# A change to a kernel

A Trainium2 kernel in raw Bass. Each change is traced through the code before it is run; then its result is given, and at the end why.

## The inputs

From the reference program:

~~~python
D_MODEL = 1024
BATCH = 1
SEQ = 256
DEPTH = 2
GRID_W = 64
CTX_LEN = 256
N_MOD = 6
EPS = 1e-6
D_CONV = D_MODEL // 2
CONV_WIDTH = 31
D_POOL = D_MODEL // 2
POOL_WINDOWS = (2, 4, 8, 16)
POOL_GROUP = D_POOL // len(POOL_WINDOWS)
EVEN_IN = 2 * D_CONV + D_POOL
EVEN_MIX = D_CONV + D_POOL
MLA_HEADS = 4
Q_LORA = D_MODEL // 4
KV_LORA = D_MODEL // 8
QK_NOPE = 128
QK_ROPE = 64
V_HEAD = 128
DIFF_HEADS = 4
DIFF_QK = 64
DIFF_V = 128
DIFF_QK_COLS = DIFF_HEADS * 2 * DIFF_QK
Q_COLS = Q_LORA + DIFF_QK_COLS
KV_COLS = KV_LORA + QK_ROPE + DIFF_QK_COLS + DIFF_HEADS * DIFF_V
ODD_IN = Q_COLS + KV_COLS
ODD_MIX = MLA_HEADS * V_HEAD + DIFF_HEADS * DIFF_V
MLA_SCALE = (QK_NOPE + QK_ROPE) ** -0.5
DIFF_SCALE = DIFF_QK ** -0.5
ROPE_BASE = 10000.0
Q_BLOCK = 128
N_EXPERTS = 32
N_GROUPS = 8
EXPERTS_PER_GROUP = N_EXPERTS // N_GROUPS
TOP_K = 2
D_EXPERT = 256
N_EVEN = (DEPTH + 1) // 2
N_ODD = DEPTH // 2
kernel_name = "hybrid_conv_pool_mla_diffattn_moe_dit"
~~~

The reference program's inputs, by name, type and shape:

~~~text
x: float32 [1, 256, 1024]
c: float32 [1, 1024]
ctx: float32 [1, 256, 1024]
c_ctx: float32 [1024]
mod_w: float32 [2, 1024, 6144]
mod_b: float32 [2, 6144]
norm_g: float32 [2, 2, 1024]
even_w_in: float32 [1, 1024, 1536]
conv_dw_w: float32 [1, 31, 512]
conv_dw_b: float32 [1, 512]
conv_ln_g: float32 [1, 512]
conv_ln_b: float32 [1, 512]
pool_w: float32 [1, 4, 128, 128]
pool_scale: float32 [1, 512]
even_w_out: float32 [1, 1024, 1024]
odd_w_in: float32 [1, 1024, 1984]
mla_g_cq: float32 [1, 256]
mla_w_uq: float32 [1, 256, 768]
mla_g_ckv: float32 [1, 128]
mla_w_ukv: float32 [1, 128, 1024]
qk_g_mla: float32 [1, 2, 192]
qk_g_diff: float32 [1, 2, 64]
diff_lambda: float32 [1, 4, 64]
diff_sub_g: float32 [1, 128]
odd_w_out: float32 [1, 1024, 1024]
router_w: float32 [1024, 32]
router_b: float32 [32]
moe_w_gate: float32 [2, 32, 1024, 256]
moe_w_up: float32 [2, 32, 1024, 256]
moe_w_down: float32 [2, 32, 256, 1024]
~~~

## The kernel

This version passes the check below. Parts that the changes do not touch are left out, as marked.

~~~python
from contextlib import ExitStack
import math
import numpy as np
import concourse.bass as bass
from concourse import mybir
P = 128
D = 1024
KC = D // P
NT = 4
HALF = 256
TOK = 512
N_MOD = 6
# ... lines 13 to 21 left out
ST = 64
NOROW = 1024
# ... lines 24 to 31 left out
AX = mybir.AxisListType
# ... lines 33 to 126 left out
def generator_kernel(nc, a, out):
    STREAM = stream_plan()
    where = {u: n for n, u in enumerate(STREAM)}
    PLACES = slot_plan(STREAM)
    with ExitStack() as ctx:
# ... lines 132 to 134 left out
        def sem(name):
            if name not in sems:
                sems[name] = ctx.enter_context(nc.semaphore(name))
            return sems[name]
# ... lines 139 to 146 left out
        X = sb("X", [P, NT, D])
        ring = sb("ring", [P, RING, 4096])
        hT = sb("hT", [P, KC, TOK])
        B = sb("B", [P, 4096])
        GB = sb("GB", [P, 2, D])
# ... lines 152 to 154 left out
        WORK = sb("WORK", [P, 8576])
        small = sb("small", [P, 860])
        smalli = sb("smalli", [P, 72], U32)
        bank = [ctx.enter_context(nc.psum_tensor(f"bank{i}", [P, 512], F32)) for i in range(8)]
        h2d = nc.dram_tensor("h2_rows", (TOK, D), F32, kind="Internal").ap()
        xa = nc.dram_tensor("x_old", (TOK, D), F32, kind="Internal").ap()
        xb = nc.dram_tensor("x_new", (TOK, D), F32, kind="Internal").ap()
        HALVES = "t (h c) -> (t h) c"
        def C(name, lo=0, hi=None):
            s, e = CONST[name]
            return cst[:, s + lo:(e if hi is None else s + hi)]
        ident = C("ident")
        used = [0]
        def cut(n):
            used[0] += n
            return small[:, used[0] - n:used[0]]
        ss = cut(4)
        rstd = cut(4)
        XS = B[:, :].rearrange("p (i d) -> p i d", i=NT)
        mixT = B[:, :].rearrange("p (m t) -> p m t", m=8)
        def flat(n):
            at = PLACES[n][0]
            if at == WORK_SLOT:
                return WORK[:, 4480:8576]
            if at == X_SLOT:
                return X[:, :, :].rearrange("p i d -> p (i d)")
# ... lines 181 to 186 left out
        def passed(eng):
            eng.sem_inc(sem("passed"), 1)
# ... lines 189 to 207 left out
            return whole(n, a["down_pack"][L, e])
        def routing(L):
            nt, c, over, ntile = moe_plan(L)
# ... lines 211 to 217 stand in the diff
            used[0] = base
            return r
        ITEMS = ([("ckv", t, 0) for t in range(4)] + [("ql", t, 0) for t in (2, 3)]
# ... lines 221 to 225 left out
        wk = WORK
        big = wk[:, 0:1024]
        onehot = wk[:, 1024:1536]
        brhs = wk[:, 1536:1536 + 4 * 110]
# ... lines 230 to 236 left out
        XG = [hw[0:ST, 1024 * i:1024 * i + 1024] for i in (0, 1)]
# ... lines 238 to 261 left out
        def freed(n):
# ... lines 263 to 269 left out
            if u[0] == "oin":
                return "proj_mm", 1 + max(i for i, it in enumerate(ITEMS) if it[0] == u[1])
# ... lines 272 to 367 left out
        def attention_pe(pe):
# ... lines 369 to 401 left out
            def turn_o(i):
# ... lines 403 to 407 left out
                pe.transpose(bank[6][:, 0:P], OR[i % 2], ident).then_inc(sem("o_turned"), 1)
# ... lines 409 to 417 left out
        def attention_scalar(act, mod_copy):
# ... lines 419 to 443 left out
            for i, (kind, t, p) in enumerate(ITEMS):
# ... lines 445 to 452 left out
                if kind == "vd":
                    act.wait_ge(sem("xs"), 12)
# ... lines 455 to 483 left out
            def o_squares(i):
# ... lines 485 to 488 left out
                act.activation(OR[j], bank[5][:, 0:P], ACT.Square, accum_out=oss[:, j:j + 1]).then_inc(sem("o_squares"), 1)
# ... lines 490 to 503 left out
        def moe_scalar(act, L, gate_rows, experts):
            nt, c, over, ntile = moe_plan(L)
# ... lines 506 to 509 left out
            for i in range(2 * nt):
                act.wait_ge(sem("h2_turned"), 8 * L + i + 1)
                act.activation(B[:, 512 * i:512 * i + 512], bank[3 + i % 2][:, :], ACT.Copy).then_inc(sem("h2_rows"), 1)
# ... lines 513 to 521 left out
        def bump(eng, names):
            for name, n in names:
                eng.sem_inc(sem(name), n)
        def overflow_count(eng, L):
            eng.wait_ge(sem("slots_ready"), L + 1)
# ... lines 527 to 541 left out
        def overflow_pe(pe, L):
            n = overflow_count(pe, L)
            with pe.If(n > 0):
                pe.wait_ge(sem("y_used_0"), GROUPS * (L + 1))
                for name in ("over_gu", "over_down"):
                    pe.sem_inc(sem(f"{name}{L}"), 1)
# ... lines 548 to 579 left out
        def overflow_vector(dve, L):
            c = moe_plan(L)[1]
            n = overflow_count(dve, L)
            with dve.If(n > 0):
                steps = (4, 3)[L]
                dve.sem_inc(sem(f"over_he{L}"), 1)
                dve.sem_inc(sem(f"over_rows{L}"), 1)
                with dve.Fori(0, n) as j:
# ... lines 588 to 597 left out
                    if L == 0:
                        gate = YO[0]
                        dve.scalar_tensor_tensor(out=gate, in0=GM[1], scalar=msk[:, bass.ds(j + 8 * c, 1)], in1=GM[0],
                                                 op0=ALU.mult, op1=ALU.add).then_inc(sem(f"over_t1{L}"), 1)
# ... lines 602 to 604 left out
                    dve.tensor_tensor(YO[0], YO[0], XR[0], ALU.add).then_inc(sem(f"over_rows{L}"), 1)
# ... lines 606 to 621 left out
        def overflow_pool(pool, L, n):
            c = moe_plan(L)[1]
            with pool.If(n > 0):
                with pool.Fori(0, n) as j:
                    pool.tensor_copy(smalli[:, 34:35], smalli[:, bass.ds(j + (4 + 8 * c), 1)])
                    pool.tensor_copy(smalli[:, 35:36], smalli[:, bass.ds(j + (48 + 8 * c), 1)]).then_inc(sem(f"over_index{L}"), 1)
# ... lines 628 to 631 left out
                    grp = pool.value_load(smalli[0:1, bass.ds(j + 26, 1)], min_val=0, max_val=GROUPS - 1)
# ... lines 633 to 651 left out
        def nth(tag):
            return ("a0", "m0", "a1", "m1").index(tag)
        def gates_before(tag):
            return {"a0": 0, "m0": 4, "a1": 6, "m1": 8}[tag]
        def x_tiles(tag):
            return (2, 3) if tag == "m1" else (0, 1, 2, 3)
        def norm_of(tag):
            return int(tag[1]), int(tag[0] == "m"), 3 * int(tag[0] == "m")
        def stream_cols(tag):
            return [(1, 0, 256)] if tag == "m1" else [(0, 0, 256), (1, 256, 512)]
        @block.sync
        def _(sp):
            def load(n, pairs):
                at, before, last = PLACES[n]
                if last is not None:
                    s, v = freed(last)
                    if s in ("gu_done", "down_done"):
                        expert_slot_freed(sp, STREAM[last][1], s, v)
                    else:
                        sp.wait_ge(sem(s), v)
                elif at == WORK_SLOT:
                    save_rows(STREAM[n][1])
                elif at == X_SLOT:
                    L = STREAM[n][1]
                    sp.wait_ge(sem("x_saved"), (64, 96)[L])
                    sp.wait_ge(sem("xs"), (8, 14)[L])
# ... lines 678 to 684 stand in the diff
            sp.dma_start(rows[0:96, 0, :], a["mod_b"].rearrange("i (v p) -> (i v) p", p=P)).then_inc(sem("rows_in"), 16)
            sp.dma_start(rows[0:124, 1, :], a["conv_dw_w"][0].rearrange("t (c p) -> (t c) p", p=P)).then_inc(sem("rows_in"), 16)
            for n, u in enumerate(STREAM):
                if n == 1:
                    sp.wait_ge(sem("rows_in"), 16 * 14)
                if n in (3, 4):
                    tokens = a[("ctx", "x")[n - 3]][0].rearrange("(i p) d -> i p d", p=P)
                    for i in range(2):
                        sp.dma_start(X[:, 2 * (n - 3) + i, :], tokens[i]).then_inc(sem("x_in"), 16)
                if u == ('oin', 'ckv'):
                    sp.wait_ge(sem("moe_done"), 1)
                    for t in range(NT):
                        sp.dma_start(X[:, t, :], xb[t * P:(t + 1) * P, :]).then_inc(sem(f"x_back_{t // 2}"), 16)
                load(n, load_sources(u) if u[0] not in ("gu", "down") else expert_sources(u[1], u[2], n, u[0]))
            sp.wait_ge(sem("x_saved"), 96)
        @block.tensor
        def _(pe):
            pe.wait_ge(sem("rows_in"), 16 * 14)
            pe.wait_ge(sem("const_in"), 16)
            pe.transpose(bank[7][:, 0:128], rows[:, 0, :], ident)
            pe.transpose(bank[7][:, 128:252], rows[0:124, 1, :], ident[0:124, 0:124])
            pe.transpose(bank[7][:, 256:294], rows[0:NROWS3, 2, :], ident[0:NROWS3, 0:NROWS3]).then_inc(sem("par_turned"), 1)
# ... lines 707 to 719 left out
            def mod_turn(i):
# ... lines 721 to 723 left out
                for c in range(4):
                    mm = pe.matmul(bank[7][:, 4 * c:4 * c + 4], MR[:, i % 2, c * P:(c + 1) * P], C("sel"), start=True, stop=True)
# ... lines 726 to 729 left out
            def turn_x(tag, tiles):
                for i in range(len(tiles) // 2):
                    pe.wait_ge(sem("xs"), 4 * nth(tag) + 2 * i + 2)
                    for k in range(KC):
                        u = KC * i + k
                        if u >= 4:
                            pe.wait_ge(sem(f"ht_{k % 2}"), 8 * nth(tag) + u // 2 - 1)
                        for j in range(2):
                            mm = pe.transpose(bank[u % 4][:, j * P:(j + 1) * P], XS[:, tiles[2 * i + j], k * P:(k + 1) * P], ident)
                        mm.then_inc(sem("turned"), 1)
            def gates(tag, L, v, streams, banks):
                n = 0
                for s in streams:
                    for h in range(2):
                        if n >= 2:
                            pe.wait_ge(sem("gate_rows"), gates_before(tag) + n - 1)
                        for c in range(4):
                            mm = pe.matmul(bank[banks[n % 2]][:, c * P:(c + 1) * P],
                                           mods[:, L, v, 4 * h + c, s:s + 1].to_broadcast([P, P]), ident, start=True, stop=True)
                        mm.then_inc(sem("gate_mms"), 1)
                        n += 1
            def moe_gates(L, banks):
                for n, col in enumerate((mods[:, 0, 5, :, 0:1], gdiff.unsqueeze(2)) if L == 0 else (mods[:, 1, 5, :, 1:2],)):
                    for c in range(4):
                        for h in range(2):
                            k = 4 * h + c
                            mm = pe.matmul(bank[banks[n]][ST * h:ST * h + ST, c * P:(c + 1) * P], col[:, k, :].to_broadcast([P, ST]), ident,
                                           start=True, stop=True)
                    mm.then_inc(sem("gate_mms"), 1)
            def project_out(L, lhs, tiles, first=0, between=None):
                for h in range(2):
# ... lines 761 to 763 left out
                    for j, t in enumerate(tiles):
                        i = h * len(tiles) + j
# ... lines 766 to 772 left out
            def route(L):
                nt, c, over, ntile = moe_plan(L)
                for i in range(2):
                    pe.wait_ge(sem(f"ht_{i}"), 8 * nth(f"m{L}") + (8, 4)[L])
# ... lines 777 to 781 left out
                for t in range(nt):
                    mm = pe.matmul(bank[2][:, t * 32:t * 32 + 32], MR[:, 0, t * P:(t + 1) * P], C("sel32"), start=True, stop=True)
                mm.then_inc(sem("logits"), 1)
                def h_rows(tiles):
                    for t in tiles:
                        for h in range(2):
# ... lines 788 to 790 left out
                            for k in range(4):
                                mm = pe.transpose(bank[3 + i % 2][:, k * P:(k + 1) * P], hT[:, 4 * h + k, t * P:(t + 1) * P], ident)
                            mm.then_inc(sem("h2_turned"), 1)
# ... lines 794 to 805 stand in the diff
                for t in range(nt):
                    mm = pe.matmul(bank[6][:, 0:5 * ntile], onehot[:, t * P:(t + 1) * P],
                                   brhs[:, t * 5 * ntile:(t + 1) * 5 * ntile], start=t == 0, stop=t == nt - 1)
# ... lines 809 to 814 left out
            def experts(L):
                c = moe_plan(L)[1]
                G0, U0 = GROUPS * L, STEPS * L
                def turn_rows(g, s):
# ... lines 819 to 821 left out
                    elif g and c == 2:
                        pe.wait_ge(sem("hg_1"), G0 + g)
                    for k in range(KC):
                        mm = pe.transpose(bank[0][:, k * ST:(k + 1) * ST], XG[s][:, k * P:(k + 1) * P], ident[0:ST, 0:ST])
                    mm.then_inc(sem(f"hg_turned_{s}"), 1)
                def gate_up(u, s, middle=None):
# ... lines 828 to 835 left out
                    elif u:
                        pe.wait_ge(sem("he_1"), U0 + u)
                    dst = bank[7] if s else bank[1 + u % 2]
                    for k in range(KC):
                        if k == KC // 2 and middle:
                            middle()
                        for x in range(2):
                            mm = pe.matmul(dst[ST * x:ST * x + ST, :], HG[s][:, k, :], slot(units[x])[:, k, :], start=k == 0, stop=k == KC - 1)
                    mm.then_inc(sem(f"gu_done_{s}"), 1)
                def turn_hidden(u, s):
                    pe.wait_ge(sem(f"he_{s}"), U0 + u + 1)
                    for f in range(2):
                        mm = pe.transpose(bank[3 + s][:, f * P:(f + 1) * P], HE[s][:, f * P:(f + 1) * P], ident)
                    mm.then_inc(sem(f"he_turned_{s}"), 1)
                def down(u, s):
# ... lines 851 to 857 left out
                    for f in range(2):
                        for x in range(2):
                            for h in range(2):
                                mm = pe.matmul(bank[5 + s][ST * h:ST * h + ST, :], HET[s][:, f, ST * x:ST * x + ST],
# ... lines 862 to 871 left out
                pe.wait_ge(sem("slots_ready"), L + 1)
# ... lines 873 to 957 left out
            for m in range(4):
                if m == 0:
                    pe.wait_ge(sem("ln_rows"), 4)
                for t in range(NT):
                    mm = pe.transpose(bank[m][:, t * P:(t + 1) * P], LNS[:, t, m * P:(m + 1) * P], ident)
# ... lines 963 to 968 left out
            def layer1_mods(i):
                if i == 1:
                    mod_multiply(6)
                elif i == 2:
# ... lines 973 to 979 left out
            pe.wait_ge(sem("gate_rows"), gates_before("a1"))
            turn_x("m0", range(4))
# ... lines 982 to 985 left out
            turn_x("a1", range(4))
# ... lines 987 to 991 left out
            gates("a1", 1, 2, (1,), (4, 5))
# ... lines 993 to 995 left out
            turn_x("m1", (2, 3))
# ... lines 997 to 1000 left out
        def _(act):
# ... lines 1002 to 1007 left out
                act.dma_start(rows[r - 256:r - 256 + n, 2, :], src).then_inc(sem("rows_in"), 16)
            act.wait_ge(sem("par_ready"), 1)
            act.activation(csg[:, :], par[:, R_CCTX:R_CCTX + 16], ACT.Sigmoid).then_inc(sem("cs_sig"), 1)
# ... lines 1011 to 1019 stand in the diff
                                   accum_out=ss[:, t:t + 1]).then_inc(sem("ss"), 1)
            def mod_copy(i):
                act.wait_ge(sem("mod_mm"), i + 1)
                act.activation(MR[:, i % 2, :], bank[6][:, :], ACT.Copy).then_inc(sem("mod_rows"), 1)
            def mod_columns(i):
                L, v = MOD_PAIRS[i]
# ... lines 1026 to 1033 left out
            def hcols(tag):
                L, n, v = norm_of(tag)
                act.wait_ge(sem("gsc"), 2 * L + n + 1)
                for i, (s, lo, hi) in enumerate(stream_cols(tag)):
                    for k in range(0, KC, 2):
                        u = KC * i + k
                        act.wait_ge(sem("turned"), 16 * nth(tag) + u + 1)
# ... lines 1041 to 1050 left out
            def moe_gate_rows(L, banks):
                for n, b in enumerate(banks):
                    act.wait_ge(sem("gate_mms"), gates_before(f"m{L}") + n + 1)
                    act.activation(GM[n], bank[b][:, :], ACT.Copy).then_inc(sem("gate_rows"), 1)
            def experts(L):
# ... lines 1056 to 1070 left out
                act.wait_ge(sem("slots_ready"), L + 1)
# ... lines 1072 to 1147 left out
        def attention_vector(dve, link):
            tt, ts, red = dve.tensor_tensor, dve.tensor_scalar, dve.tensor_reduce
# ... lines 1150 to 1153 left out
            red(lam[:, 0:2], lamp.rearrange("p (a d) -> p a d", a=2), AX.X, ALU.add).then_inc(sem("lam_dots"), 1)
            ts(subs[:, 0:1], par[:, R_SUBG:R_SUBG + 1], 1.0 - LAM_INIT, None, ALU.mult).then_inc(sem("lam_dots"), 1)
# ... lines 1156 to 1182 left out
            def rows_of(i):
# ... lines 1184 to 1197 left out
                if kind == "kvm":
                    two = src[:, :].rearrange("p (h d) -> p h d", h=2)[:, :, 0:P]
                    tt(qn[:, 0:256].rearrange("p (h d) -> p h d", h=2), two, rb_, ALU.mult).then_inc(sem("item_dve"), 1)
                    tt(rt.rearrange("p (h d) -> p h d", h=2), KR[:, t, :].unsqueeze(1).to_broadcast([P, 2, 64]),
                       r.unsqueeze(2).to_broadcast([P, 2, 64]), ALU.mult).then_inc(sem("rows_done"), 1)
# ... lines 1203 to 1218 left out
                else:
                    dve.nop()
                    dve.sem_inc(sem("rows_done"), 1)
# ... lines 1222 to 1238 left out
            def maxima(i):
# ... lines 1240 to 1242 left out
                for m in range(1 + d):
                    ins = red(mx[:, o + m:o + m + 1], bank[o + m][:, :], AX.X, ALU.max)
                link(ins)
                ts(nb[:, o:o + 1 + d], mx[:, o:o + 1 + d], -(MLA_SCALE, DIFF_SCALE)[d], None, ALU.mult).then_inc(sem("max_done"), 1)
            def normalize(i):
# ... lines 1248 to 1251 left out
                if d:
                    link(ins)
                    tt(ri[:, u + 1:u + 2], ri[:, u + 1:u + 2], lam[:, 5:6], ALU.mult)
                    link(ts(EX[:, i % 2, 0, :], EX[:, i % 2, 0, :], ri[:, u:u + 1], None, ALU.mult))
                    ins = dve.scalar_tensor_tensor(out=EX[:, i % 2, 0, :], in0=EX[:, i % 2, 1, :], scalar=ri[:, u + 1:u + 2],
                                                   in1=EX[:, i % 2, 0, :], op0=ALU.mult, op1=ALU.add)
                ins.then_inc(sem("probs_ready"), 1)
            def output_rows(i):
# ... lines 1260 to 1268 left out
                ts(OR[i % 2], bank[5][:, 0:P], scale, None, ALU.mult).then_inc(sem("o_rows"), 1)
# ... lines 1270 to 1277 left out
        def _(dve):
            link = Chain(dve, "vector_chain")
            tt, ts, red = dve.tensor_tensor, dve.tensor_scalar, dve.tensor_reduce
# ... lines 1281 to 1293 left out
            def norm_scale(L, n):
                dve.wait_ge(sem("mod_cols"), 6 * L + (2 if n == 0 else 5))
                g = par[:, R_NORM + 16 * L + 8 * n:R_NORM + 16 * L + 8 * n + 8]
# ... lines 1297 to 1311 stand in the diff
                        ts(hT[:, k, lo:hi], bank[u % 4][:, 0:HALF], gsc[:, L, n, k, s:s + 1], mods[:, L, v, k, s:s + 1],
                           ALU.mult, ALU.add).then_inc(sem("ht_1"), 1)
            def add_out(L, streams):
                nj = 2 * len(streams)
                dve.wait_ge(sem("gate_rows"), gates_before(f"a{L}") + 2 * len(streams))
                for h in range(2):
                    for j in range(nj):
                        i = h * nj + j
                        dve.wait_ge(sem("out_mm"), 8 * L + i + 1)
# ... lines 1321 to 1326 stand in the diff
                dve.wait_ge(sem("scored"), L + 1)
                link(tt(r["biased"].rearrange("p (t e) -> p t e", t=nt), r["score"].rearrange("p (t e) -> p t e", t=nt),
                        brow[:, B_RB:B_RB + 32].unsqueeze(1).to_broadcast([P, nt, 32]), ALU.add))
# ... lines 1330 to 1332 left out
                m1, m2, m3 = (r["m12"][:, nt * 8 * i:nt * 8 * i + nt * 8] for i in range(3))
                tt(hi, b4[:, :, :, 0], b4[:, :, :, 1], ALU.max)
                link(tt(lo, b4[:, :, :, 0], b4[:, :, :, 1], ALU.min))
                tt(m1, hi[:, :, 0], hi[:, :, 1], ALU.max)
# ... lines 1337 to 1339 left out
                link(tt(r["gs"], m1, m2, ALU.add))
                v8 = lambda x: x.rearrange("p (t g) -> p t g", t=nt)
                over8 = lambda x: x.unsqueeze(2).to_broadcast([P, nt, 8])
                link(red(r["gm"], v8(r["gs"]), AX.X, ALU.max))
# ... lines 1344 to 1350 stand in the diff
                    link(tt(big[:, 0:nt * 32].rearrange("p (g e) -> p g e", e=4), src.rearrange("p (g e) -> p g e", e=4),
                            G.unsqueeze(2).to_broadcast([P, nt * 8, 4]), ALU.mult))
                    link(red(dst[:, 0:nt * 4].rearrange("p (t e) -> p t e", t=nt),
                             big[:, 0:nt * 32].rearrange("p (t g e) -> p t e g", t=nt, g=8), AX.X, ALU.add))
                s4 = r["sel4"][:, 0:nt * 4].rearrange("p (t e) -> p t e", t=nt)
                cmp_ = big[:, 0:nt * 16].rearrange("p (t e j) -> p t e j", t=nt, e=4)
                eq_ = big[:, 64:64 + nt * 16].rearrange("p (t e j) -> p t e j", t=nt, e=4)
                sj = s4.unsqueeze(2).to_broadcast([P, nt, 4, 4])
                se = s4.unsqueeze(3).to_broadcast([P, nt, 4, 4])
                tt(cmp_, sj, se, ALU.is_gt)
                link(tt(eq_, sj, se, ALU.is_equal))
                link(tt(eq_.rearrange("p t e j -> p t (e j)"), eq_.rearrange("p t e j -> p t (e j)"),
                        C("tie").unsqueeze(1).to_broadcast([P, nt, 16]), ALU.mult))
                link(tt(cmp_.rearrange("p t e j -> p (t e j)"), cmp_.rearrange("p t e j -> p (t e j)"), eq_.rearrange("p t e j -> p (t e j)"), ALU.add))
                w4 = r["w4"][:, 0:nt * 4]
                link(red(w4, cmp_.rearrange("p t e j -> p (t e) j"), AX.X, ALU.add))
                link(dve.scalar_tensor_tensor(out=w4, in0=w4, scalar=2.0, in1=r["sc1"][:, 0:nt * 4], op0=ALU.is_lt, op1=ALU.mult))
                w4t = w4.rearrange("p (t e) -> p t e", t=nt)
# ... lines 1369 to 1413 stand in the diff
                link(red(r["gov"][:, 0:over], big[:, 0:8 * over].rearrange("p (j g) -> p j g", g=8), AX.X, ALU.add))
# ... lines 1415 to 1427 stand in the diff
                def group_cols(g, s):
                    dve.wait_ge(sem(f"hg_turned_{s}"), G0 + g + 1)
                    dve.tensor_copy(HG[s].rearrange("p k s -> p (k s)"), bank[0][:, :]).then_inc(sem(f"hg_{s}"), 1)
# ... lines 1431 to 1438 left out
                def out_rows(g, s):
# ... lines 1440 to 1442 left out
                    if L == 0:
                        at, gate = c * g + s, YO[s]
                        link(dve.scalar_tensor_tensor(out=gate, in0=GM[1], scalar=msk[:, at:at + 1], in1=GM[0],
                                                      op0=ALU.mult, op1=ALU.add))
# ... lines 1447 to 1450 left out
                    dve.tensor_tensor(YO[s], YO[s], XR[s], ALU.add).then_inc(sem(f"y_rows_{s}"), 1)
# ... lines 1452 to 1482 left out
            norm_scale(0, 0)
            norm_rows("a0")
            for m in range(4):
# ... lines 1486 to 1490 left out
                for j in range(TAPS):
# ... lines 1492 to 1495 left out
                    if j == 0:
                        ins = ts(acc, src, w, par[:, R_DWB + m:R_DWB + m + 1], ALU.mult, ALU.add)
                    elif j == 1:
                        ins = ts(acc, src, w, None, ALU.mult)
                    else:
                        ins = dve.scalar_tensor_tensor(out=acc, in0=src, scalar=w, in1=acc, op0=ALU.mult, op1=ALU.add)
                    ins.then_inc(sem("tap_done"), 1)
                dve.wait_ge(sem("tap_done"), (m + 1) * TAPS)
                tt(CV[:, m, :], ACC[0], ACC[1], ALU.add).then_inc(sem("conv_done"), 1)
                dve.wait_ge(sem("conv_done"), m + 1)
            for t in range(NT):
# ... lines 1507 to 1510 left out
            for t in range(NT):
                ts(LNS[:, t, :], bank[t][:, :], mv[:, 2 * t:2 * t + 1], lrs[:, t:t + 1], ALU.subtract, ALU.mult).then_inc(sem("ln_rows"), 1)
            dve.wait_ge(sem("mod_cols"), 6)
            tt(gdiff, mods[:, 0, 5, :, 1], mods[:, 0, 5, :, 0], ALU.subtract).then_inc(sem("gate_diff"), 1)
# ... lines 1515 to 1522 stand in the diff
            overflow_vector(dve, 0)
# ... lines 1524 to 1531 stand in the diff
            overflow_vector(dve, 1)
        @block.gpsimd
        def _(pool):
            link = Chain(pool, "pool_chain")
            pool.dma_start(cst[:, :], a["const"][:, 0:NCONST - 4 * HALF]).then_inc(sem("const_in"), 16)
# ... lines 1537 to 1547 stand in the diff
                        i = h * len(tiles) + j
# ... lines 1549 to 1564 stand in the diff
                        put_new(pool, L, s, 48 + g * c + s).then_inc(sem(f"y_stored_{s}"), 16)
                def old_rows(g):
                    for s in range(c):
# ... lines 1568 to 1571 left out
                def gather(g):
                    for s in range(c):
                        if g:
                            pool.wait_ge(sem(f"gathered_{s}"), 128 * L + 16 * g)
# ... lines 1576 to 1581 stand in the diff
                for g in range(GROUPS):
                    if g + 2 < GROUPS:
                        gather(g + 2)
# ... lines 1585 to 1590 left out
                pool.sem_inc(sem("moe_done"), 1)
            pool.wait_ge(sem("const_in"), 16)
            rstd_of("a0")
# ... lines 1594 to 1600 left out
            invcnt = B[:, 2048:2048 + 4 * HALF]
            pool.dma_start(invcnt, a["const"][:, NCONST - 4 * HALF:]).then_inc(sem("const_in"), 16)
            pool.wait_ge(sem("const_in"), 32)
            for g, w in enumerate(WINDOWS):
# ... lines 1605 to 1608 left out
                while k < w:
                    width -= k
                    dst = TA if src is not TA else TB
                    link(pool.tensor_tensor(dst[:, :, 0:width], src[:, :, 0:width], src[:, :, k:k + width], ALU.add))
# ... lines 1613 to 1615 left out
                link(pool.tensor_tensor(dst[:, :, 0:HALF], src[:, :, PADP - w // 2:PADP - w // 2 + HALF],
                                        invcnt[:, g * HALF:(g + 1) * HALF].unsqueeze(1).to_broadcast([P, 2, HALF]), ALU.mult))
                pool.tensor_tensor(s3, dst[:, :, 0:HALF], PP[:, g, :, PADP:PADP + HALF], ALU.subtract).then_inc(sem("pooled"), 1)
            pool.wait_ge(sem("ln_stats"), NT)
# ... lines 1620 to 1626 stand in the diff
                if kind == "vd":
                    continue
                c = count(i, NORMED)
# ... lines 1630 to 1633 left out
                power(r, ssq[:, 8 * (c % 2):8 * (c % 2) + n], n, 1.0 / w, "rs_ready")
            for i, (d, h, t) in enumerate(UNITS):
                if d:
# ... lines 1637 to 1643 stand in the diff
        "diff_lambda", "diff_sub_g", "router_w", "router_b"]
def packed(inputs):
    def cols(w, pieces):
# ... lines 1647 to 1661 left out
    d = np.asarray(inputs["moe_w_down"]).reshape(2, EXPERTS // 2, 2, 2, P, D)
    out["down_pack"] = d.transpose(0, 1, 4, 2, 3, 5).reshape(2, EXPERTS // 2, P, 4096)
    return {n: np.ascontiguousarray(v) for n, v in out.items()}
def kernel(**inputs):
# ... lines 1666 to 1673 left out
    out = nc.dram_tensor("latents", (1, HALF, D), F32, kind="ExternalOutput").ap()
# ... lines 1675 to 1677 left out
~~~

## The check

Each version is built for the chip and then run in the instruction-level simulator with its race detector on. The run must end, and the outputs must be finite and agree with the reference within bounds. A version can fail by a data race, a semaphore race, a deadlock, NaN or inf, wrong values, a read of memory that it has not written, or a refusal by the build. The simulator fills memory that was never written with NaN and refuses most reads of bytes that still belong to an earlier tile. The race detector takes semaphore waits and drains, with what follows from them, as order. Queue order serves between TensorE's matmuls and transposes, except in the row-tile case below; on another engine it does not order a compute instruction's write after an earlier compute instruction's read, whatever the distance. It also counts as data races, when nothing orders them, two engines on one PSUM bank and 32-partition quadrant, reads included; two matmuls from different row tiles of one tiling mode into one bank and quadrant; and two Pool instructions in which different Q7 cores both read or both write the same 16 partitions, the cores being counted from each operand's start partition. A wait on an engine's compute instruction covers its earlier compute instructions. Most reads of SBUF or PSUM bytes last written under another tensor's name are refused, padding included.

## Change 1, to the kernel above

~~~diff
--- before.py
+++ after.py
@@ -211,7 +211,7 @@
             base = used[0]
             r = {}
             for name, w in (("score", nt * 32), ("biased", nt * 32), ("hl", nt * 16 * 2), ("m12", nt * 8 * 3), ("gs", nt * 8),
-                            ("gm", nt), ("G", nt * 8), ("sel4", nt * 8), ("w4", nt * 8), ("wsum", nt), ("winv", nt),
+                            ("gm", nt), ("G", nt * 8 + 8), ("sel4", nt * 8), ("w4", nt * 8), ("wsum", nt), ("winv", nt),
                             ("sc1", nt * 8), ("rank", nt), ("q", nt), ("m", nt), ("tile", nt), ("isov", nt), ("tmp", nt * 2), ("ov", 8),
                             ("excl", 8), ("posf", nt), ("gov", 8)):
                 r[name] = cut(w)
@@ -678,7 +678,7 @@
                 for dst, src in pairs:
                     sp.dma_start(dst, src).then_inc(sem(f"weights_in{at}"), 16)
             def save_rows(L):
-                sp.wait_ge(sem("x_done"), L + 1)
+                sp.wait_ge(sem("x_added"), (8, 12)[L])
                 for j, t in enumerate(x_tiles(f"m{L}")):
                     sp.dma_start(xa[j * P:(j + 1) * P, :], X[:, t, :]).then_inc(sem("x_saved"), 16)
             sp.dma_start(rows[96:128, 0, :], a["norm_g"].rearrange("i n (c p) -> (i n c) p", p=P)).then_inc(sem("rows_in"), 16)
@@ -794,12 +794,11 @@
                 h_rows(range(nt // 2))
                 pe.wait_ge(sem("groups"), L + 1)
                 G = routing(L)["G"]
-                for t in range(nt):
-                    for s in range(t + 1):
-                        mm = pe.matmul(bank[5][:, 8 * t:8 * t + 8], C("lower") if s == t else C("ones"),
-                                       G[:, 8 * s:8 * s + 8], start=s == 0, stop=s == t)
+                n8 = 8 * nt + 8
+                pe.matmul(bank[5][:, 0:n8], C("lower"), G[:, 0:n8], start=True, stop=False)
                 for s in range(nt):
-                    mm = pe.matmul(bank[5][:, 64:72], C("ones"), G[:, 8 * s:8 * s + 8], start=s == 0, stop=s == nt - 1)
+                    mm = pe.matmul(bank[5][:, 8 * s + 8:n8].rearrange("p (b g) -> p b g", g=8), C("ones"),
+                                   G[:, 8 * s:8 * s + 8].unsqueeze(1).to_broadcast([P, nt - s, 8]), start=False, stop=s == nt - 1)
                 mm.then_inc(sem("ranks"), 1)
                 h_rows(range(nt // 2, nt))
                 pe.wait_ge(sem("onehot"), L + 1)
@@ -1011,9 +1010,9 @@
             def square_rows(tag):
                 if tag == "a0":
                     act.wait_ge(sem("x_in"), 64)
-                elif tag != "a1":
-                    act.wait_ge(sem("x_done"), norm_of(tag)[0] + 1)
-                for t in x_tiles(tag):
+                for j, t in enumerate(x_tiles(tag)):
+                    if tag[0] == "m":
+                        act.wait_ge(sem("x_added"), 8 * norm_of(tag)[0] + len(x_tiles(tag)) + j + 1)
                     if tag == "a1":
                         act.wait_ge(sem(f"x_back_{t // 2}"), 32)
                     act.activation(XS[:, t, :], X[:, t, :], ACT.Square,
@@ -1297,15 +1296,19 @@
                 for s in range(2):
                     ins = dve.scalar_tensor_tensor(out=gsc[:, L, n, :, s], in0=mods[:, L, 3 * n + 1, :, s], scalar=1.0, in1=g, op0=ALU.add, op1=ALU.mult)
                 ins.then_inc(sem("gsc"), 1)
+            def scaled(tag, j):
+                t = x_tiles(tag)[j]
+                dve.wait_ge(sem("rstd"), 4 * nth(tag) + j + 1)
+                ts(XS[:, t, :], X[:, t, :], rstd[:, t:t + 1], None, ALU.mult).then_inc(sem("xs"), 1)
             def norm_rows(tag):
                 L, n, v = norm_of(tag)
-                t = x_tiles(tag)
-                for i in range(len(t) // 2):
-                    dve.wait_ge(sem("rstd"), 2 * nth(tag) + i + 1)
-                    for j in t[2 * i:2 * i + 2]:
-                        ts(XS[:, j, :], X[:, j, :], rstd[:, j:j + 1], None, ALU.mult).then_inc(sem("xs"), 1)
+                if tag[0] == "a":
+                    for j in range(4):
+                        scaled(tag, j)
                 dve.wait_ge(sem("gsc"), 2 * L + n + 1)
                 for i, (s, lo, hi) in enumerate(stream_cols(tag)):
+                    if tag[0] == "m" and i == len(stream_cols(tag)) - 1:
+                        scaled(tag, len(x_tiles(tag)) - 1)
                     for k in range(1, KC, 2):
                         u = KC * i + k
                         dve.wait_ge(sem("turned"), 16 * nth(tag) + u + 1)
@@ -1321,6 +1324,8 @@
                         if i >= 2:
                             dve.wait_ge(sem("x_added"), 8 * L + i - 1)
                         tt(OUTT[i % 2], bank[OUT_BANKS[L][i % 2]][:, :], GB[:, streams[j // 2], 512 * h:512 * h + 512], ALU.mult).then_inc(sem("out_used"), 1)
+                        if h == 1 and j:
+                            scaled(f"m{L}", j - 1)
             def route(L):
                 nt, c, over, ntile = moe_plan(L)
                 r = routing(L)
@@ -1344,7 +1349,8 @@
                 link(tt(v8(m1), v8(r["gs"]), over8(r["gm"]), ALU.is_equal))
                 link(tt(v8(m2), v8(m1), C("gdown").unsqueeze(1).to_broadcast([P, nt, 8]), ALU.mult))
                 link(red(r["gm"], v8(m2), AX.X, ALU.max))
-                G = r["G"]
+                G = r["G"][:, 0:8 * nt]
+                link(dve.memset(r["G"][:, 8 * nt:8 * nt + 8], 0.0))
                 tt(v8(G), v8(m2), over8(r["gm"]), ALU.is_equal).then_inc(sem("groups"), 1)
                 dve.wait_ge(sem("groups"), L + 1)
                 for src, dst in ((r["biased"], r["sel4"]), (r["score"], r["sc1"])):
@@ -1369,45 +1375,46 @@
                 link(red(r["wsum"], w4t, AX.X, ALU.add))
                 link(dve.reciprocal(r["winv"], r["wsum"]))
                 link(tt(w4t, w4t, r["winv"].unsqueeze(2).to_broadcast([P, nt, 4]), ALU.mult))
+                gid = r["tmp"][:, nt:2 * nt]
+                link(tt(v8(big[:, 0:nt * 8]), v8(G), C("gup").unsqueeze(1).to_broadcast([P, nt, 8]), ALU.mult))
+                link(red(gid, v8(big[:, 0:nt * 8]), AX.X, ALU.add))
+                link(ts(gid, gid, float(c), None, ALU.mult))
+                vals = r["sel4"][:, 0:5 * nt].rearrange("p (t v) -> p t v", t=nt)
+                dve.tensor_copy(vals[:, :, 0:1], C("tok", 0, nt).unsqueeze(2))
+                link(dve.tensor_copy(vals[:, :, 1:5], w4t))
                 dve.wait_ge(sem("ranks"), L + 1)
                 nthr = nt * 2 - 1
+                totals = bank[5][:, 8 * nt:8 * nt + 8]
                 link(tt(big[:, 0:nt * 8], bank[5][:, 0:nt * 8], G, ALU.mult))
                 link(red(r["rank"], v8(big[:, 0:nt * 8]), AX.X, ALU.add))
+                link(tt(big[:, 0:nt * nthr].rearrange("p (t s) -> p t s", t=nt), r["rank"].unsqueeze(2).to_broadcast([P, nt, nthr]),
+                        C("thr", 0, nthr).unsqueeze(1).to_broadcast([P, nt, nthr]), ALU.is_ge))
+                link(red(r["q"], big[:, 0:nt * nthr].rearrange("p (t s) -> p t s", t=nt), AX.X, ALU.add))
+                link(dve.scalar_tensor_tensor(out=r["m"], in0=r["q"], scalar=-float(ST), in1=r["rank"], op0=ALU.mult, op1=ALU.add))
+                tt(onehot[:, 0:nt * P].rearrange("p (t s) -> p t s", t=nt), C("iota64").unsqueeze(1).to_broadcast([P, nt, P]),
+                   r["m"].unsqueeze(2).to_broadcast([P, nt, P]), ALU.is_equal)
                 no = nthr - (c - 1)
-                link(tt(big[:, 0:8 * no].rearrange("p (g s) -> p g s", g=8), bank[5][:, 64:72].unsqueeze(2).to_broadcast([P, 8, no]),
+                link(tt(big[:, 0:8 * no].rearrange("p (g s) -> p g s", g=8), totals.unsqueeze(2).to_broadcast([P, 8, no]),
                         C("thr", c - 1, nthr).unsqueeze(1).to_broadcast([P, 8, no]), ALU.is_gt))
                 link(red(r["ov"], big[:, 0:8 * no].rearrange("p (g s) -> p g s", g=8), AX.X, ALU.add))
                 link(tt(big[:, 0:64].rearrange("p (g j) -> p g j", g=8), C("before").rearrange("p (g j) -> p g j", g=8),
                         r["ov"].unsqueeze(1).to_broadcast([P, 8, 8]), ALU.mult))
                 link(red(r["excl"], big[:, 0:64].rearrange("p (g j) -> p g j", g=8), AX.X, ALU.add))
-                link(tt(big[:, 0:nt * nthr].rearrange("p (t s) -> p t s", t=nt), r["rank"].unsqueeze(2).to_broadcast([P, nt, nthr]),
-                        C("thr", 0, nthr).unsqueeze(1).to_broadcast([P, nt, nthr]), ALU.is_ge))
-                link(red(r["q"], big[:, 0:nt * nthr].rearrange("p (t s) -> p t s", t=nt), AX.X, ALU.add))
-                link(dve.scalar_tensor_tensor(out=r["m"], in0=r["q"], scalar=-64.0, in1=r["rank"], op0=ALU.mult, op1=ALU.add))
-                link(ts(r["isov"], r["q"], float(c), None, ALU.is_ge))
-                for i, vec in enumerate((r["excl"], C("gup"))):
-                    link(tt(v8(big[:, 0:nt * 8]), v8(G), vec.unsqueeze(1).to_broadcast([P, nt, 8]), ALU.mult))
-                    link(red(r["tmp"][:, i * nt:(i + 1) * nt], v8(big[:, 0:nt * 8]), AX.X, ALU.add))
-                ex, gid = r["tmp"][:, 0:nt], r["tmp"][:, nt:2 * nt]
-                link(dve.scalar_tensor_tensor(out=ex, in0=gid, scalar=-float(c), in1=ex, op0=ALU.mult, op1=ALU.add))
+                ts(r["isov"], r["q"], float(c), None, ALU.is_ge)
+                tt(r["tile"], r["q"], gid, ALU.add)
+                link(tt(v8(big[:, 0:nt * 8]), v8(G), r["excl"].unsqueeze(1).to_broadcast([P, nt, 8]), ALU.mult))
+                ex = r["tmp"][:, 0:nt]
+                link(red(ex, v8(big[:, 0:nt * 8]), AX.X, ALU.add))
+                link(tt(ex, ex, gid, ALU.subtract))
                 link(dve.scalar_tensor_tensor(out=ex, in0=ex, scalar=7.0 * c, in1=r["isov"], op0=ALU.add, op1=ALU.mult))
-                link(dve.scalar_tensor_tensor(out=r["tile"], in0=gid, scalar=float(c), in1=r["q"], op0=ALU.mult, op1=ALU.add))
                 link(tt(r["tile"], r["tile"], ex, ALU.add))
-                vals = big[:, 0:5 * nt].rearrange("p (t v) -> p t v", t=nt)
                 mask = big[:, 32:32 + nt * ntile].rearrange("p (t n) -> p t n", t=nt)
-                dve.tensor_copy(vals[:, :, 0:1], C("tok", 0, nt).unsqueeze(2))
-                dve.tensor_copy(vals[:, :, 1:5], w4[:, 0:4 * nt].rearrange("p (t e) -> p t e", e=4))
-                tt(onehot[:, 0:nt * P].rearrange("p (t s) -> p t s", t=nt), C("iota64").unsqueeze(1).to_broadcast([P, nt, P]),
-                   r["m"].unsqueeze(2).to_broadcast([P, nt, P]), ALU.is_equal)
                 link(tt(mask, C("iota", 0, ntile).unsqueeze(1).to_broadcast([P, nt, ntile]),
                         r["tile"].unsqueeze(2).to_broadcast([P, nt, ntile]), ALU.is_equal))
-                for t in range(nt):
-                    o = t * 5 * ntile
-                    ins = tt(brhs[:, o:o + 5 * ntile].rearrange("p (v n) -> p v n", v=5), mask[:, t].unsqueeze(1).to_broadcast([P, 5, ntile]),
-                             vals[:, t].unsqueeze(2).to_broadcast([P, 5, ntile]), ALU.mult)
-                ins.then_inc(sem("onehot"), 1)
+                tt(brhs[:, 0:5 * nt * ntile].rearrange("p (t v n) -> p t v n", t=nt, v=5), mask.unsqueeze(2).to_broadcast([P, nt, 5, ntile]),
+                   vals.unsqueeze(3).to_broadcast([P, nt, 5, ntile]), ALU.mult).then_inc(sem("onehot"), 1)
                 if c == 2:
-                    ts(smalli[:, 40:48], bank[5][:, 64:72], float(ST), None, ALU.is_gt)
+                    ts(smalli[:, 40:48], totals, float(ST), None, ALU.is_gt)
                 link(tt(r["excl"], r["excl"], r["ov"], ALU.add))
                 link(tt(big[:, 0:8 * over].rearrange("p (j g) -> p j g", g=8), r["excl"].unsqueeze(1).to_broadcast([P, over, 8]),
                         C("iota", 0, over).unsqueeze(2).to_broadcast([P, over, 8]), ALU.is_le))
@@ -1415,13 +1422,13 @@
                 ts(smalli[:, 26:26 + over], r["gov"][:, 0:over], float(GROUPS - 1), None, ALU.min)
                 dve.tensor_copy(smalli[:, 33:34], r["excl"][:, 7:8])
                 dve.wait_ge(sem("slots"), L + 1)
+                ts(smalli[:, 4:4 + ntile], bank[6][:, 0:ntile], float(NOROW), None, ALU.add).then_inc(sem("rows_known"), 1)
                 for x in range(2):
                     dve.tensor_copy(cwt[ST * x:ST * x + ST, 0:2 * ntile].rearrange("p (n q) -> p q n", q=2),
                                     bank[6][ST * x:ST * x + ST, ntile:5 * ntile].rearrange("p (q x n) -> p x q n", q=2, x=2)[:, x])
                 if L == 0:
                     ts(msk, bank[6][:, 0:ntile], float(HALF - NOROW), None, ALU.is_ge)
-                ts(smalli[:, 48:48 + ntile], bank[6][:, 0:ntile], 2.0, C("hoff"), ALU.mult, ALU.add)
-                ts(smalli[:, 4:4 + ntile], bank[6][:, 0:ntile], float(NOROW), None, ALU.add).then_inc(sem("slots_ready"), 1)
+                ts(smalli[:, 48:48 + ntile], bank[6][:, 0:ntile], 2.0, C("hoff"), ALU.mult, ALU.add).then_inc(sem("slots_ready"), 1)
             def experts(L):
                 c = moe_plan(L)[1]
                 G0, U0 = GROUPS * L, STEPS * L
@@ -1515,8 +1522,8 @@
             for m in range(4):
                 dve.wait_ge(sem("ln_sig"), m + 1)
                 tt(mixT[:, m, :], mixT[:, m, :], SGL[m % 2], ALU.mult).then_inc(sem("mix_done"), 1)
+            norm_scale(0, 1)
             add_out(0, (0, 1))
-            norm_scale(0, 1)
             norm_rows("m0")
             route(0)
             experts(0)
@@ -1524,8 +1531,8 @@
             norm_scale(1, 0)
             norm_rows("a1")
             attention_vector(dve, link)
+            norm_scale(1, 1)
             add_out(1, (1,))
-            norm_scale(1, 1)
             norm_rows("m1")
             route(1)
             experts(1)
@@ -1537,11 +1544,13 @@
             def power(dst, src, n, scale, name):
                 link(pool.tensor_scalar(dst, src, scale, EPS, ALU.mult, ALU.add))
                 pool.tensor_tensor(dst, dst, C("half", 0, 1).to_broadcast([P, n]), ALU.pow).then_inc(sem(name), 1)
+            def rstd_tile(tag, j):
+                t = x_tiles(tag)[j]
+                pool.wait_ge(sem("ss"), 4 * nth(tag) + j + 1)
+                power(rstd[:, t:t + 1], ss[:, t:t + 1], 1, 1.0 / D, "rstd")
             def rstd_of(tag):
-                t = x_tiles(tag)
-                for i in range(len(t) // 2):
-                    pool.wait_ge(sem("ss"), 4 * nth(tag) + 2 * i + 2)
-                    power(rstd[:, t[2 * i]:t[2 * i] + 2], ss[:, t[2 * i]:t[2 * i] + 2], 2, 1.0 / D, "rstd")
+                for j in range(len(x_tiles(tag))):
+                    rstd_tile(tag, j)
             def add_out(L, tiles):
                 for h in range(2):
                     for j, t in enumerate(tiles):
@@ -1549,16 +1558,15 @@
                         pool.wait_ge(sem("out_used"), 8 * L + i + 1)
                         x = X[:, t, 512 * h:512 * h + 512]
                         pool.tensor_tensor(x, x, OUTT[i % 2], ALU.add).then_inc(sem("x_added"), 1)
-                pool.wait_ge(sem("x_added"), 8 * L + 2 * len(tiles))
-                pool.sem_inc(sem("x_done"), 1)
+                        if h == 1:
+                            rstd_tile(f"m{L}", j)
             def experts(L):
                 nt, c, over, ntile = moe_plan(L)
                 for t in range(nt):
                     pool.wait_ge(sem("h2_rows"), 8 * L + 2 * t + 2)
                     pool.dma_start(h2d[t * P:(t + 1) * P, :], B[:, t * D:(t + 1) * D]).then_inc(sem("h2_stored"), 16)
                 pool.wait_ge(sem("h2_stored"), 64 * L + 16 * nt)
-                pool.wait_ge(sem("slots_ready"), L + 1)
-                pool.wait_ge(sem("x_saved"), (64, 96)[L])
+                pool.wait_ge(sem("rows_known"), L + 1)
                 def store(g):
                     for s in range(c):
                         pool.wait_ge(sem(f"y_rows_{s}"), 8 * L + g + 1)
@@ -1576,6 +1584,8 @@
                             pool.wait_ge(sem(f"hg_turned_{s}"), 8 * L + g)
                         take_rows(pool, L, s, 4 + g * c + s).then_inc(sem(f"gathered_{s}"), 16)
                 gather(0)
+                pool.wait_ge(sem("slots_ready"), L + 1)
+                pool.wait_ge(sem("x_saved"), (64, 96)[L])
                 old_rows(0)
                 gather(1)
                 n = overflow_count(pool, L)
@@ -1620,7 +1630,6 @@
             link(pool.tensor_scalar(lrs[:, :], mv.rearrange("p (t a) -> p a t", a=2)[:, 1], EPS, None, ALU.add))
             pool.tensor_tensor(lrs[:, :], lrs[:, :], C("half", 0, 1).to_broadcast([P, 4]), ALU.pow).then_inc(sem("ln_rstd"), 1)
             add_out(0, (0, 1, 2, 3))
-            rstd_of("m0")
             experts(0)
             rstd_of("a1")
             for i, (kind, t, p) in enumerate(ITEMS):
@@ -1637,7 +1646,6 @@
                     pool.wait_ge(sem("o_squares"), i - 7)
                     power(ors[:, i % 2:i % 2 + 1], oss[:, i % 2:i % 2 + 1], 1, 1.0 / P, "o_rstd")
             add_out(1, (2, 3))
-            rstd_of("m1")
             experts(1)
 _INS = ["x", "c", "ctx", "c_ctx", "mod_b", "norm_g", "conv_dw_w", "conv_dw_b", "conv_ln_g", "conv_ln_b",
         "pool_w", "pool_scale", "mla_g_cq", "mla_g_ckv", "qk_g_mla", "qk_g_diff",
~~~

### Trace

1. Hunks in order.
 - `routing`: "G" widens from nt*8 to nt*8+8 columns of `small`.
 - `save_rows`: waits `x_added` at (8,12) instead of `x_done`.
 - PE `route`: the rank matmuls into bank 5 become one `lower` matmul plus nt `ones` matmuls; totals move from columns 64:72 to 8nt:8nt+8.
 - `square_rows`: per-tile wait on `x_added`; writes `XS[:, t, :]`.
 - DVE `scaled`, `norm_rows`, `add_out`: tile scaling moves into the output projection; touches XS, X, `rstd`, `xs`.
 - DVE `route`: memset of G's tail, arithmetic reordered, `vals` moved into sel4, brhs in one instruction, `rows_known` added.
 - DVE main: `norm_scale(L, 1)` moves before `add_out`.
 - Pool: `rstd_tile`, `add_out` without `x_done`, `experts` waiting on `rows_known` before `gather(0)`, other waits after it; `rstd_of("m0")` and `rstd_of("m1")` removed.

2. G's width. For nt=4 the cuts sum to 128+128+128+96+32+4+40+32+32+4+4+32+4+4+4+4+4+8+8+8+4+8 = 716 of the 860 columns. The base before them stands partly in left-out lines, so the total cannot be formed; growth is 8 columns.

3. Rank matmuls, nt=4: n8=40. The first writes columns 0:40 with start=True, clearing bank 5's bits and setting those of 0:40. s=0 adds ones·G0 to 8:40, 4 blocks, rhs broadcast to [P,4,8]. s=1 adds to 16:40, 3 blocks. s=3 adds to 32:40, one block. So block t holds lower·G_t plus all earlier tiles, and block 4 holds the sum of all, since `memset(r["G"][:, 8*nt:8*nt+8], 0.0)` zeroes the tail. For nt=2: n8=24, s=0 reaches 8:24, s=1 reaches 16:24. By the Trainium skill's PSUM page, a matmul without `first_mm` adds where the bit is set; every later target column was set by the first matmul. The memset is linked before the `groups` increment, so PE sees it. Shapes and values hold.

4. Totals. `totals = bank[5][:, 8 * nt:8 * nt + 8]` feeds both former readers of 64:72. No printed reader of 64:72 remains.

5. `vals` in sel4: width 5nt=20 of 32 (nt=4), 10 of 16 (nt=2). sel4's last readers are `cmp_` and `eq_`, before linked instructions. w4t is linked before the copy. The unlinked copy of column 0 and the linked copy of 1:5 write disjoint columns. `mask` at big 32 and `big[:, 0:32]` do not depend on `vals` any more. Closed. The onehot write is unlinked, but the linked instructions after it and the final `onehot` increment cover it.

6. `x_added` counts. L0: h in 0..1, j in 0..3, i=4h+j, values 1..8. L1: 9..12. `save_rows` at 8 and 12 means every add is done. `square_rows("m0")` waits 0+4+j+1 = 5..8, tile j's second half. "m1" waits 8+2+j+1 = 11, 12. X itself is final for the tile. Every printed wait on `x_done` is gone along with its increment.

7. `rstd` counts: a0 1..4, m0 5..8, a1 9..12, m1 13..14, matching `4 * nth(tag) + j + 1`. `xs`: 4, 8, 12, 14, as `(8, 14)[L]` and `turn_x` want.

8. Could the new interleave deadlock? DVE at i=5 (h=1, j=1) waits `x_added` 4, writes OUTT[1], then `scaled("m0", 0)` waits rstd 5. Pool after i=4 increments x_added to 5, then waits ss 5, which ACT gives after x_added 5. Pool then goes on to i=5. At i=7 DVE scales tile 2. Tile 3 is scaled in `norm_rows` before the second stream; the first stream's `turned` needs only xs 6, given by tiles 0 and 1. No cycle in L0. For L1, `norm_scale(1, 1)` waits mod_cols 11; where PE issues that is partly left out.

9. What did `x_done` order besides X? `XS = B[:, :]...` viewed as 4 tiles of 1024, and `mixT = B[:, :]...` viewed as 8 blocks of 512: the same bytes. XS tile 0 is B[0:1024] = mixT blocks 0 and 1. Blocks 0 to 3 of the mixer output are written by `tt(mixT[:, m, :], mixT[:, m, :], SGL[m % 2], ALU.mult).then_inc(sem("mix_done"), 1)` immediately before `add_out(0, ...)`. mixT has exactly the 8 blocks of the 1024-deep output projection. `project_out`'s call and its inner matmul are left out, but no other printed buffer holds this product, so its `lhs` is taken to be mixT: each (h, t) contracts over all blocks m, columns t*P:(t+1)*P.

10. Run it for L0. PE's order is `for h ... for j, t in enumerate(tiles)`, so i=4..7 are tiles 0..3 of h=1. ACT's Square of tile 0 waits x_added 5, which implies out_used 5 and out_mm 5: matmul groups i=0..4 only. Groups i=5, 6, 7 still have to read mixT blocks 0 and 1: for i=7, B[384:512] and B[896:1024]. Square writes `XS[:, 0, :]` = B[0:1024] meanwhile. Does anything hold ACT back? Its only new wait is `x_added`, and before the change x_added had to be 8, hence out_mm 8, so every group had finished.

11. DVE repeats it: `scaled("m0", 0)` at i=5 has seen `out_mm` 6, so groups 6 and 7 may be unread; it writes B[0:1024] too. With two output banks alternating by i % 2, group 7 needs bank i%2=1 released by `out_used` 6, which DVE gives just before `scaled`; ACT's Square needs only x_added 5. So the PE read and the ACT write have no edge between them, in either direction, and the overlap is real rather than remote. If ACT wins, the tiles also get squares instead of mix values.

12. Layer 1, XS tiles 2 and 3 are B[2048:4096]; which buffer holds its mix is not printed, and layer 0 comes first.

13. Pool `experts`: `gather(0)` after `rows_known`, which follows the index write to smalli[4:4+ntile], and after `h2_stored`. Its destination XG, and what `slots_ready` or `x_saved` also guarded there, rest partly on left-out lines: `hw` is not shown. `old_rows` and stores stay behind both waits.

14. Weighing: counts, ranks and routing arithmetic hold. The per-tile squares and scaling write B while later groups of the same output projection still read mixT in B, with no semaphore between them. The one assumption is that `lhs` is mixT. The forecast is a data race on B between TensorE's read and ScalarE's or VectorE's write, met in layer 0, ahead of any wrong value.

Verdict before the run: it fails with a data race (chance of passing: 20 in 100).

### Result

The version failed with a data race.

~~~text
RaceCondition: Single-core race (core 0)
WRITE(B) without proper synchronization with prior op READ(B) which is PE instruction #368, but this WRITE is only synchronized with PE instructions through #363.
Prior Instruction I-838 :  PE Matmult out=[dt.float32@bank5_set:[[512, 128], [1, 512]]] in=[dt.float32@ring_set+16384:[[28672, 128], [1, 512]], dt.float32@B_set+128:[[4096, 128], [1, 128]]] start_tensor_calc=False stop_tensor_calc=False tile_size=(128, 128) tile_position=(0, 0) 
Current Instruction I-4356 : ACT Activation wait:S[x_added]>=5 out=[dt.float32@B_set:[[4096, 128], [1, 1024]], dt.float32@small_set:[[860, 128], [1, 1]]] in=[dt.float32@X_set:[[4096, 128], [1, 1024]], 0, 1, 0] func=ActivationFunctionType.Square  update:S[ss]++1
~~~

## Trying a fix

Steps 9 to 11 found this: ACT's Square, released by `x_added` 5, writes `B` 0 to 1023, while PE #368, at `B` + 128 into bank 5, is covered only through #363. A repair can order `XS` writes after the last `out_mm` increment; ACT's wait also covers `scaled`.

~~~diff
--- before.py
+++ after.py
@@ -1011,4 +1011,6 @@
                 if tag == "a0":
                     act.wait_ge(sem("x_in"), 64)
+                if tag[0] == "m":
+                    act.wait_ge(sem("out_mm"), 8 * norm_of(tag)[0] + 2 * len(x_tiles(tag)))
                 for j, t in enumerate(x_tiles(tag)):
                     if tag[0] == "m":
~~~

`out_mm` 8 and 12 end the two projections, and `scaled` inherits that order through `ss` and `rstd`. The old `x_done` implied the same counts for ACT. DVE gives `out_used` 6 before it waits for `rstd` 5, so the last group can likely finish without a cycle. Two risks rest on left-out lines: the earlier `norm_scale(1, 1)` and the placement of `hw`, which `gather(0)` now fills sooner. They leave a moderate doubt. Chance of passing: 72 in 100.

The patched version passed the check.

The run confirms the cause in the simulator; the patched version was not run on a chip. The patch cures the fault and is not wider than needed in layer 0: the last group reads tokens 384:512 of all eight `mixT` blocks, so it overlaps each `XS` tile. It gives up the overlap of the squares with the last projection groups. The layer 1 wait was not tested alone, and the forecast's two risks rest on left-out lines.

## Why change 1 failed

The rule is the check's: a write must be ordered after an earlier read of the same bytes on another engine, by a semaphore wait or a drain, or what follows from one. `XS` and `mixT` are two views of `B`, and before the change the wait on `x_done` covered all eight groups.

A chip could be harmed: the Trainium skill's overview says unsynchronised engines sharing memory are a real hazard, and the matmul could take squares as mix values.

The trace in hindsight. Steps 9 to 11 decided it, with the pair named in step 10; their counts and columns hold.

One slip, step 9: "immediately before `add_out(0, ...)`". In the changed code `norm_scale(0, 1)` stands between them; the finding is unaffected.

Step 9's `lhs` being `mixT` was a guess on left-out lines; the message's Matmult reading `B` confirms it. Step 2's total and what steps 8, 12 and 13 left open also rested on left-out lines. The patched version keeps the wider "G", the earlier `norm_scale(1, 1)` and the earlier `gather(0)`, and passed, so none of them failed the check there. Where layer 1 keeps its mix, and whether the failing version had the same gap there, stays unsettled, since the patch adds its wait in both layers.

To carry over. When a coarse "all done" wait is replaced by per-tile waits, list every buffer the old wait protected, including other views of the same storage, and check which reads or writes of it the new count leaves open.
